# A change to a kernel

A Trainium2 kernel in Tile for eight cores. Each change is traced through the code before it is run; then its result is given, and at the end why.

## The inputs

From the reference program:

~~~python
D_MODEL = 2048
BATCH = 1
SEQ = 512
DEPTH = 1
CHUNK = 64
W_A = D_MODEL // 2
W_B = D_MODEL // 2
D_MIX = W_A + W_B
H_A = 8
D_K = W_A // H_A
D_V = W_A // H_A
CONV_WIDTH = 31
N_IN = 4 * W_A + 3 * W_B
EPS = 1e-6
LB_FLOOR = 1e-30
kernel_name = "hgrn2_conformer_hybrid_trunk"
_drawn_inputs = setup_float32
def setup_float32(seed: int = 0) -> dict:
    key = jax.random.key(0)
    ks = jax.random.split(key, 12)
    f32 = jnp.float32
    x = jax.random.normal(ks[0], (BATCH, SEQ, D_MODEL), f32)
    pre_norm_g = 1.0 + 0.05 * jax.random.normal(ks[1], (DEPTH, D_MODEL), f32)
    post_norm_g = 1.0 + 0.05 * jax.random.normal(ks[2], (DEPTH, D_MODEL), f32)
    w_in = jax.random.normal(ks[3], (DEPTH, D_MODEL, N_IN), f32) * D_MODEL ** -0.5
    lb_logits = 0.5 * jax.random.normal(ks[4], (DEPTH, W_A), f32)
    hg_norm_g = 1.0 + 0.05 * jax.random.normal(ks[5], (DEPTH, D_V), f32)
    dw_kernel = jax.random.normal(ks[6], (DEPTH, CONV_WIDTH, W_B), f32) * CONV_WIDTH ** -0.5
    dw_bias = 0.02 * jax.random.normal(ks[7], (DEPTH, W_B), f32)
    conv_ln_g = 1.0 + 0.05 * jax.random.normal(ks[8], (DEPTH, W_B), f32)
    conv_ln_b = 0.02 * jax.random.normal(ks[9], (DEPTH, W_B), f32)
    w_out = jax.random.normal(ks[10], (DEPTH, D_MIX, D_MODEL), f32) * D_MIX ** -0.5
    return {"x": x, "pre_norm_g": pre_norm_g, "post_norm_g": post_norm_g, "w_in": w_in,
            "lb_logits": lb_logits, "hg_norm_g": hg_norm_g, "dw_kernel": dw_kernel,
            "dw_bias": dw_bias, "conv_ln_g": conv_ln_g, "conv_ln_b": conv_ln_b, "w_out": w_out}
def setup_float32(seed=0):
    import zlib
    import numpy as np
    out = dict(_drawn_inputs(seed))
    spreads = {}
    factors = {'dw_bias': 3.836, 'conv_ln_g': 2.777, 'conv_ln_b': 7.651}
    for name, (base, spread) in spreads.items():
        noise = np.random.default_rng([zlib.crc32(name.encode()), seed]).standard_normal(out[name].shape)
        drawn = base * np.exp(spread * noise) if base else spread * noise
        out[name] = __import__('jax').numpy.asarray(drawn.astype(out[name].dtype))
    for name, factor in factors.items():
        out[name] = (out[name] * factor).astype(out[name].dtype)
    return out
def setup_inputs():
    return {k: jnp.asarray(v).astype(jnp.bfloat16) for k, v in setup_float32(0).items()}
~~~

## The kernel

This version passes the check below.

~~~python
import numpy as np
import ml_dtypes
import concourse.bass as bass
import concourse.tile as tile
from concourse import mybir
from concourse.libnrt import CoreAddress, get_dma_mask_from_physical
from concourse.replica_groups import logical_to_physical_core_id
F32 = mybir.dt.float32
BF = mybir.dt.bfloat16
U16 = mybir.dt.uint16
ALU = mybir.AluOpType
ACT = mybir.ActivationFunctionType
AX = mybir.AxisListType
P = 128
T = 512
D = 2048
KT = D // P
NTT = T // P
DS = D // 8
TAPS = 31
EPS = 1e-6
LB_FLOOR = 1e-30
CL = 192
LEVELS = [1, 2, 4, 8, 16, 32, 64]
GROUPS = [list(range(8))]
G_Q, G_F, G_V, G_GA, G_U, G_UG, G_GB = range(7)
R_LB, R_HG, R_DB, R_LG, R_LBI, R_DW, R_ALL = 0, 1, 2, 3, 4, 5, 36
NTB = 8
AW = T + 4 * (NTB - 1)
def input_shard_spec():
    ax = ("core_a", "core_b", "hbm")
    return {
        "lb_logits": (None, ax),
        "dw_kernel": (None, None, ax),
        "dw_bias": (None, ax),
        "conv_ln_g": (None, ax),
        "conv_ln_b": (None, ax),
        "post_norm_g": (None, ax),
        "w_out": (None, None, ax),
    }
C_MASK, C_ONE2, C_I4, C_ALL = 0, 448, 456, 488
def _const_tables():
    s = np.arange(P)[:, None]
    masks = []
    for m in LEVELS:
        nb = P // (2 * m)
        t = np.concatenate([np.arange(j * 2 * m + m, j * 2 * m + 2 * m) for j in range(nb)])[None, :]
        masks.append(((s // (2 * m)) == (t // (2 * m))) & ((s % (2 * m)) < m))
    masks = np.concatenate(masks, axis=1).astype(np.float32)
    one2 = np.zeros((P, 8), np.float32)
    one2[:, 0] = 1.0
    one2[:, 3] = 1.0
    one2[:, 4] = 1.0 / P
    i4 = np.tile(np.eye(32, dtype=np.float32), (4, 1))
    cb = np.concatenate([masks, one2, i4], axis=1).astype(ml_dtypes.bfloat16)
    return cb
def kernel(tc: tile.TileContext, ins: dict, outs: list) -> None:
    nc = tc.nc
    out = outs[0]
    x = ins["x"][0]
    w_in = ins["w_in"][0]
    w_out = ins["w_out"][0]
    pid = nc.partition_id()
    cb_np = _const_tables()
    cb_d = nc.inline_tensor(cb_np, name="cbtab")
    ET = mybir.EngineType
    from contextlib import ExitStack
    with ExitStack() as es:
        const = es.enter_context(tc.sbuf_pool(name="const", bufs=1))
        big = es.enter_context(tc.sbuf_pool(name="big", bufs=1))
        wk = es.enter_context(tc.sbuf_pool(name="wk", bufs=2))
        pp = es.enter_context(tc.psum_pool(name="pp", bufs=1))
        pt = es.enter_context(tc.psum_pool(name="pt", bufs=3))
        py = es.enter_context(tc.psum_pool(name="py", bufs=4))
        es.enter_context(tc.manual_schedule(
            engines={ET.PE, ET.DVE, ET.Activation, ET.Pool, ET.SP}))
        V, A, G, PE = nc.vector, nc.scalar, nc.gpsimd, nc.tensor
        wg = {g: big.tile([P, KT, P], BF, name=f"w{g}") for g in range(7)}
        wo = big.tile([P, KT, DS], BF, name="wo")
        ident_t = const.tile([P, P], BF, name="ident")
        ident = ident_t[:]
        gvec = const.tile([KT, P], BF, name="gvec")
        vec = const.tile([R_ALL, P], BF, name="vec")
        cb = const.tile([P, C_ALL], BF, name="cb")
        gpost = const.tile([P, DS], BF, name="gpost")
        def load_w(g, k0_=0, k1_=KT):
            nc.sync.dma_start(
                out=wg[g][:, k0_:k1_, :],
                in_=w_in[k0_ * P:k1_ * P, bass.ds(pid * P + g * 1024, P)].rearrange("(k p) n -> p k n", p=P))
        xf = big.tile([P, NTT, D], BF, name="xf")
        def xs(i):
            return xf[:, i, bass.ds(pid * DS, DS)]
        def load_x(h0, h1):
            nc.sync.dma_start(out=xf[:, :, h0 * DS:h1 * DS], in_=x[:, h0 * DS:h1 * DS].rearrange("(i p) n -> p i n", p=P))
        for h in range(3):
            load_x(h, h + 1)
        for c in range(4):
            if c < 3:
                load_w(G_F, 4 * c, 4 * c + 4)
            for h in ((3, 4), (5, 6), (7,), ())[c]:
                load_x(h, h + 1)
        load_w(G_F, 12, 14)
        load_w(G_F, 14, 16)
        load_w(G_UG, 0, 4)
        load_w(G_UG, 4, 8)
        nc.sync.dma_start(out=cb[:], in_=cb_d[:, :])
        load_w(G_UG, 8, 12)
        load_w(G_UG, 12, 16)
        A.dma_start(out=gvec[:], in_=ins["pre_norm_g"].rearrange("a (k p) -> (a k) p", p=P))
        A.preload_act_table_set("sigmoid_and_others")
        def load_rest():
            for k in range(0, KT, 4):
                load_w(G_U, k, k + 4)
            for g in (G_Q, G_V, G_GA, G_GB):
                load_w(g)
            nc.sync.dma_start(out=wo[:], in_=w_out.rearrange("(k p) n -> p k n", p=P))
            nc.sync.dma_start(out=gpost[:], in_=ins["post_norm_g"][:, :].to_broadcast([P, DS]))
        ones = const.tile([P, P], BF, name="ones")
        V.memset(ones[:], 1.0)
        G.affine_select(ident, ones[:], [[1, P]], ALU.is_equal, 0.0, base=0, channel_multiplier=-1)
        G.dma_start(out=vec[R_LB:R_LB + 1, :], in_=ins["lb_logits"][:, :])
        G.dma_start(out=vec[R_DW:R_DW + TAPS, :], in_=ins["dw_kernel"][0])
        G.dma_start(out=vec[R_HG:R_HG + 1, :], in_=ins["hg_norm_g"][:, :])
        G.dma_start(out=vec[R_LBI:R_LBI + 1, :], in_=ins["conv_ln_b"][:, :])
        G.dma_start(out=vec[R_DB:R_DB + 1, :], in_=ins["dw_bias"][:, :])
        G.dma_start(out=vec[R_LG:R_LG + 1, :], in_=ins["conv_ln_g"][:, :])
        negh = const.tile([P, 4], F32, name="negh")
        G.memset(negh[:], -0.5)
        epst = const.tile([P, 1], F32, name="epst")
        G.memset(epst[:], EPS)
        euler = const.tile([P, 1], F32, name="euler")
        G.memset(euler[:], float(np.e))
        wps = pp.tile([P, T], F32, name="wps", tag="pp")
        for r in range(23):
            PE.matmul(wps[:, 0:P], lhsT=ones[:], rhs=ones[:], start=True, stop=True)
        hTk = [big.tile([P, T], BF, name=f"hT{k}") for k in range(KT)]
        ssall = big.tile([P, 8, NTT], F32, name="ssall")
        shall = big.tile([P, 8, 2 * NTT], F32, name="shall")
        mxa = [big.tile([P, 8, n], BF, name=f"mxa{h}") for h, n in enumerate((256, P, P))]
        mxb = [big.tile([P, 8, 256], BF, name=f"mxb{h}") for h in range(2)]
        ssq = [big.tile([P, 8, 1 + i // 3], F32, name=f"ssq{i}") for i in range(NTT)]
        fin = [big.tile([P, 8, DS], BF, name=f"fin{i}") for i in range(NTT)]
        cc = es.enter_context(tc.collective(
            replica_groups=GROUPS, shared_outs=[t[:] for t in [ssall, shall] + mxa + mxb + ssq + fin], sems=21))
        sem_i = [0]
        def gather(dst, src, pattern):
            s_ = cc.sems[sem_i[0]]
            sem_i[0] += 1
            inc = cc.remote_dma_broadcast_einops(dst[:], src, remote_sem=s_, repeat=pattern)
            cc.wait_inc(s_, inc, acquire=[dst[:]])
        gt = const.tile([P, KT], F32, name="gt")
        vt = const.tile([P, R_ALL], F32, name="vt")
        vtb = const.tile([P, TAPS], BF, name="vtb")
        lbt = const.tile([P, 6], F32, name="lbt")
        lg = vt[:, R_LB:R_LB + 1]
        oml = lbt[:, 4:5]
        lbf = lbt[:, 5:6]
        kbs = [big.tile([P, T], BF, name=f"kb{li}") for li in range(7)]
        st = wk.tile([P, NTT], F32, name="st", bufs=1)
        rs = wk.tile([P, NTT], F32, name="rs", bufs=1)
        rv = wk.tile([P, NTT], F32, name="rv", bufs=1)
        def hT(k):
            return hTk[k][:]
        def clear_kb(lo, hi):
            for li in range(lo, hi):
                G.memset(kbs[li][:], 0.0)
        apad = big.tile([P, AW + 4], BF, name="apad")
        G.memset(apad[:, 0:TAPS - 1], 0.0)
        G.memset(apad[:, T + TAPS - 1:], 0.0)
        wsh = const.tile([P, 4, NTB], BF, name="wsh")
        G.memset(wsh[:], 0.0)
        clear_kb(0, 7)
        fps = py.tile([P, T], F32, name="fps", tag="py")
        js = wk.tile([P, NTT, DS], BF, name="js", bufs=1)
        def pair_in(h):
            tps = []
            for k in (2 * h, 2 * h + 1):
                pool, tag = ((pt, "pt"), (pp, "pp"))[k % 4 == 3]
                ps = pool.tile([P, T], BF, name="tp", tag=tag)
                for i in range(NTT):
                    PE.transpose(ps[:, i * P:(i + 1) * P], xf[:, i, k * P:(k + 1) * P], ident)
                tps.append(ps)
            if h == 0:
                gps = py.tile([P, KT], BF, name="gps", tag="py")
                PE.transpose(gps[:], gvec[:], ident_t[0:KT, 0:KT])
                V.tensor_copy(gt[:], gps[:])
            for k, ps in zip((2 * h, 2 * h + 1), tps):
                if k % 2 == (h == 7):
                    V.tensor_scalar(hTk[k][:], ps[:], gt[:, k:k + 1], None, ALU.mult)
                else:
                    A.mul(hTk[k][:], ps[:], gt[:, k:k + 1])
        def pair_f(h):
            for k in (2 * h, 2 * h + 1) if h < 7 else (14, 15):
                PE.matmul(fps[:], lhsT=wg[G_F][:, k, :], rhs=hT(k), start=(k == 0), stop=(k == KT - 1))
        def squares():
            for i in range(NTT):
                if i % 2 == 0:
                    A.activation(js[:, i, :], xs(i), ACT.Square, accum_out=st[:, i:i + 1])
                else:
                    V.scalar_tensor_tensor(js[:, i, :], xs(i), 1.0, xs(i), ALU.mult, ALU.mult,
                                           accum_out=st[:, i:i + 1])
            gather(ssall, st[:], "R p f -> S p R f")
            G.memset(wg[G_U][:, :, 0:1], 0.0)
            load_rest()
        erep = const.tile([P, 4, 4, 32], BF, name="erep")
        def constants1():
            vps = pt.tile([P, R_ALL], BF, name="vps", tag="pt")
            PE.transpose(vps[:], vec[:], ident_t[0:R_ALL, 0:R_ALL])
            V.tensor_copy(vt[:], vps[:])
            V.tensor_copy(vtb[:], vps[:, R_DW:R_ALL])
            V.tensor_tensor(out=lbt[:, 0:1], in0=lg, in1=lg, op=ALU.max)
            V.tensor_tensor(out=lbt[:, 0:1], in0=lg, in1=lbt[:, 0:1], op=ALU.subtract)
            G.tensor_tensor(out=lbt[:, 1:2], in0=euler[:], in1=lbt[:, 0:1], op=ALU.pow)
            V.tensor_copy(erep[:], ident.rearrange("p (g c) -> p g c", g=4).unsqueeze(2).to_broadcast([P, 4, 4, 32]))
        def constants2():
            tps = pt.tile([P, 4, TAPS], F32, name="tps", tag="pt")
            for g in range(4):
                PE.matmul(tps[:, g, :], lhsT=erep[:, g, :, :].rearrange("p j c -> p (j c)"),
                          rhs=vtb[:], start=True, stop=True)
            for j in range(4):
                nb = len(range(j, TAPS, 4))
                V.tensor_copy(wsh[32 * j:32 * j + 32, :, 0:nb], tps[32 * j:32 * j + 32, :, j::4])
            V.reciprocal(lbt[:, 2:3], lbt[:, 1:2])
            V.tensor_tensor(out=lbt[:, 1:2], in0=lbt[:, 1:2], in1=lbt[:, 2:3], op=ALU.mult)
            V.tensor_tensor(out=lbt[:, 3:4], in0=lbt[:, 1:2], in1=lbt[:, 1:2], op=ALU.subtract)
            V.tensor_scalar(oml, lbt[:, 3:4], -1.0, 1.0, ALU.mult, ALU.add)
            V.tensor_scalar(lbf, lbt[:, 3:4], LB_FLOOR, None, ALU.max)
        pair_in(0)
        pair_in(1)
        pair_in(2)
        for h in range(6):
            pair_f(h)
            if h == 1:
                constants1()
            if h % 2:
                for q in ((3, 4), (5, 6), (7,))[h // 2]:
                    pair_in(q)
        squares()
        maskx = big.tile([P, 7, NTT, 64], BF, name="maskx")
        A.copy(maskx[:], cb[:, C_MASK:C_MASK + 448].rearrange("p (l j) -> p l j", l=7)
                      .unsqueeze(2).to_broadcast([P, 7, NTT, 64]))
        pair_f(6)
        pair_f(7)
        def project(g, pool, tag):
            ps = pool.tile([P, T], F32, name="pj", tag=tag)
            for k in range(KT):
                PE.matmul(ps[:], lhsT=wg[g][:, k, :], rhs=hT(k), start=(k == 0), stop=(k == KT - 1))
            return ps
        V.tensor_reduce(rv[:], ssall[:].rearrange("p r f -> p f r"), axis=AX.X, op=ALU.add)
        V.tensor_scalar(rv[:], rv[:], 1.0 / D, EPS, ALU.mult, ALU.add)
        G.tensor_tensor(out=rs[:], in0=rv[:], in1=negh[:], op=ALU.pow)
        dgr = wk.tile([P, NTT, P], BF, name="dgr", bufs=1)
        for i in range(NTT):
            V.tensor_scalar(dgr[:, i, :], ident, rs[:, i:i + 1], None, ALU.mult)
        constants2()
        ugps = py.tile([P, T], F32, name="ugps", tag="py")
        for k in range(14):
            PE.matmul(ugps[:], lhsT=wg[G_UG][:, k, :], rhs=hT(k), start=(k == 0), stop=False)
        rps = pt.tile([P, T], F32, name="rps", tag="pt")
        for i in range(NTT):
            PE.matmul(rps[:, i * P:(i + 1) * P], lhsT=ones[:], rhs=dgr[:, i, :], start=True, stop=True)
        rsb = wk.tile([P, T], F32, name="rsb", bufs=1)
        V.tensor_copy(rsb[:], rps[:])
        zf = wk.tile([P, T], F32, name="zf", bufs=1)
        wd = big.tile([P, 4, NTB, 32], BF, name="wd")
        for g in range(4):
            G.tensor_tensor(
                out=wd[:, g, :, :], in0=cb[:, C_I4:C_I4 + 32].unsqueeze(1).to_broadcast([P, NTB, 32]),
                in1=wsh[:, g, :].unsqueeze(2).to_broadcast([P, NTB, 32]), op=ALU.mult)
        sf = wk.tile([P, T], F32, name="sf", bufs=1)
        snf = wk.tile([P, T], F32, name="snf", bufs=1)
        Km = wk.tile([P, T], F32, name="Km", bufs=1)
        f = wk.tile([P, T], F32, name="f", bufs=1)
        k0 = wk.tile([P, T], BF, name="k0", bufs=1)
        for k in range(14, KT):
            PE.matmul(ugps[:], lhsT=wg[G_UG][:, k, :], rhs=hT(k), start=False, stop=(k == KT - 1))
        sug = wk.tile([P, T], F32, name="sug", bufs=1)
        tots = [f]
        def key_level(li):
            m = LEVELS[li]
            nb = T // (2 * m)
            tv = tots[-1][:].rearrange("p (b two) -> p b two", two=2)
            kv = Km[:].rearrange("p (b two m) -> p b two m", two=2, m=m)
            kbv = kbs[li][:].rearrange("p (b two m) -> p b two m", two=2, m=m)
            G.tensor_copy(kbv[:, :, 0, :], kv[:, :, 0, :])
            ntot = wk.tile([P, nb], F32, name=f"tot{li}", bufs=1)
            V.tensor_tensor(out=ntot[:], in0=tv[:, :, 0], in1=tv[:, :, 1], op=ALU.mult)
            V.tensor_tensor(out=kv[:, :, 0, :], in0=kv[:, :, 0, :],
                            in1=tv[:, :, 1:2].to_broadcast([P, nb, m]), op=ALU.mult)
            tots.append(ntot)
        V.tensor_tensor(out=zf[:], in0=fps[:], in1=rsb[:], op=ALU.mult)
        A.activation(snf[:], zf[:], ACT.Sigmoid, scale=-1.0)
        A.activation(sf[:], zf[:], ACT.Sigmoid)
        V.tensor_tensor(out=sug[:], in0=ugps[:], in1=rsb[:], op=ALU.mult)
        A.activation(sug[:], sug[:], ACT.Sigmoid)
        V.tensor_scalar(Km[:], snf[:], oml, None, ALU.mult)
        V.tensor_scalar(f[:], sf[:], oml, lbf, ALU.mult, ALU.add)
        A.copy(k0[:], Km[:])
        key_level(0)
        V.tensor_tensor(out=sug[:], in0=sug[:], in1=rsb[:], op=ALU.mult)
        key_level(1)
        ps = project(G_U, pp, "pp")
        V.tensor_tensor(out=apad[:, TAPS - 1:T + TAPS - 1], in0=ps[:], in1=sug[:], op=ALU.mult)
        key_level(2)
        acv = big.tile([P, 4, AW], BF, name="acv")
        for j in range(4):
            for g in range(4):
                o_, i_ = acv[32 * j:32 * j + 32, g, :], apad[32 * g:32 * g + 32, j:j + AW]
                if g == 3:
                    A.copy(o_, i_)
                elif g == 2:
                    G.tensor_copy(o_, i_)
                else:
                    V.tensor_copy(o_, i_)
        key_level(3)
        qps = project(G_Q, py, "py")
        cps = py.tile([P, T], F32, name="cps", tag="py")
        for b in range(NTB):
            for g in range(4):
                PE.matmul(cps[32 * g:32 * g + 32, :], lhsT=wd[:, g, b, :], rhs=acv[:, g, 4 * b:4 * b + T],
                          start=(b == 0), stop=(b == NTB - 1))
        scale = float(P) ** -0.5
        q0 = wk.tile([P, T], BF, name="q0", bufs=1)
        Qm = wk.tile([P, T], F32, name="Qm", bufs=1)
        V.scalar_tensor_tensor(q0[:], qps[:], scale, rsb[:], ALU.mult, ALU.mult)
        V.tensor_tensor(out=Qm[:], in0=q0[:], in1=f[:], op=ALU.mult)
        key_level(4)
        yb = big.tile([P, T], BF, name="yb")
        ysq = wk.tile([P, T], BF, name="ysq", bufs=1)
        shl = big.tile([P, 2, NTT], F32, name="shl")
        S = big.tile([P, T], BF, name="S")
        vps4 = pp.tile([P, NTT, P], F32, name="vps4", tag="pp")
        def values(n0, n1):
            for n in range(n0, n1):
                i, k = divmod(n, KT)
                PE.matmul(vps4[:, i, :], lhsT=hT(k)[:, i * P:(i + 1) * P], rhs=wg[G_V][:, k, :],
                          start=(k == 0), stop=(k == KT - 1))
        def merge(li, lps):
            m = LEVELS[li]
            sv = S[:].rearrange("p (b two m) -> p b two m", two=2, m=m)
            mk = maskx[:, li, :, :].rearrange("p c j -> p (c j)").bitcast(U16).rearrange("p (b m) -> p b m", m=m)
            V.copy_predicated(sv[:, :, 1, :], mk,
                              lps[:].rearrange("p c j -> p (c j)").rearrange("p (b m) -> p b m", m=m))
        gbps = py.tile([P, T], F32, name="gbps", tag="py")
        def gate(ps, g, k0_, k1_):
            for k in range(k0_, k1_):
                PE.matmul(ps[:], lhsT=wg[g][:, k, :], rhs=hT(k), start=(k == 0), stop=(k == KT - 1))
        def fill(li):
            values(min(16 * li, 64), min(16 * li + 16, 64))
            gate(gbps, G_GB, *((0, 0), (0, 0), (0, 0), (0, 0), (0, 5), (5, 10), (10, 15))[li])
        kf = wk.tile([P, T], BF, name="kf", bufs=1)
        qf = wk.tile([P, T], BF, name="qf", bufs=1)
        vsb = big.tile([P, NTT, P], BF, name="vsb")
        kn = wk.tile([P, 3, P], BF, name="kn", bufs=1)
        ybt = wk.tile([P, NTT, P], BF, name="ybt", bufs=1)
        st1 = wk.tile([P, 3, P], F32, name="st1", bufs=1)
        stb = wk.tile([P, 3, P], BF, name="stb", bufs=1)
        lv = wk.tile([P, 6, NTT], F32, name="lv", bufs=1)
        ynt = wk.tile([P, NTT, P], BF, name="ynt", bufs=1)
        yn = wk.tile([P, T], BF, name="yn", bufs=1)
        sy = wk.tile([P, T], BF, name="sy", bufs=1)
        prev = None
        for li, m in enumerate(LEVELS):
            nb = T // (2 * m)
            qv = Qm[:].rearrange("p (b two m) -> p b two m", two=2, m=m)
            tv = tots[li][:].rearrange("p (b two) -> p b two", two=2)
            qb = wk.tile([P, T // 2], BF, name=f"qb{li}", bufs=1)
            A.copy(qb[:].rearrange("p (b m) -> p b m", m=m), qv[:, :, 1, :])
            if li == 0:
                A.activation(yb[:], cps[:], ACT.Identity, bias=vt[:, R_DB:R_DB + 1])
            if li == 1:
                A.activation(ysq[:], cps[:], ACT.Square, bias=vt[:, R_DB:R_DB + 1])
            V.tensor_tensor(out=qv[:, :, 1, :], in0=qv[:, :, 1, :],
                            in1=tv[:, :, 0:1].to_broadcast([P, nb, m]), op=ALU.mult)
            if li == 1:
                V.tensor_tensor(out=S[:].rearrange("p (c t) -> p c t", c=NTT), in0=dps[:],
                                in1=ident.unsqueeze(1).to_broadcast([P, NTT, P]), op=ALU.mult)
            if prev is not None:
                merge(li - 1, prev)
            if li < 2:
                key_level(5 + li)
            if li == 2:
                G.tensor_copy(kf[:], Km[:])
            fill(li)
            if li == 0:
                dps = pt.tile([P, NTT, P], F32, name="dps", tag="pt")
                for c in range(NTT):
                    PE.matmul(dps[:, c, :], lhsT=k0[:, c * P:(c + 1) * P], rhs=q0[:, c * P:(c + 1) * P],
                              start=True, stop=True)
            if li == 6:
                A.copy(stb[:], st1[:])
                ynp = pt.tile([P, NTT, P], BF, name="ynp", tag="pt")
                for i in range(NTT):
                    PE.transpose(ynp[:, i, :], ynt[:, i, :], ident)
                gate(gbps, G_GB, 15, 16)
            lps = pt.tile([P, NTT, 64], F32, name="lps", tag="pt")
            for c in range(NTT):
                PE.matmul(lps[:, c, :], lhsT=kbs[li][:, c * P:(c + 1) * P],
                          rhs=qb[:, c * 64:(c + 1) * 64], start=True, stop=True)
            prev = lps
            if li == 1:
                sps = pt.tile([P, 2, NTT], F32, name="sps", tag="pt")
                for u, src in enumerate((yb, ysq)):
                    for i in range(NTT):
                        PE.matmul(sps[:, u, i:i + 1], lhsT=src[:, i * P:(i + 1) * P], rhs=cb[:, C_ONE2:C_ONE2 + 1],
                                  start=True, stop=True)
                A.copy(shl[:], sps[:])
                gather(shall, shl[:].rearrange("p a b -> p (a b)"), "R p f -> S p R f")
            if li == 2:
                ytp = pt.tile([P, NTT, P], BF, name="ytp", tag="pt")
                for i in range(NTT):
                    PE.transpose(ytp[:, i, :], yb[:, i * P:(i + 1) * P], ident)
                A.copy(ybt[:], ytp[:])
            if li == 3:
                kn_ps = pt.tile([P, 3, P], BF, name="kn_ps", tag="pt")
                for c in range(3):
                    PE.transpose(kn_ps[:, c, :], kf[:, c * P:(c + 1) * P], ident)
                A.copy(kn[:], kn_ps[:])
            if li == 3:
                lvs = lv[:, 0:2, :].rearrange("p a b -> p (a b)")
                V.tensor_reduce(lvs, shall[:].rearrange("p r f -> p f r"), axis=AX.X, op=ALU.add)
                V.tensor_scalar(lv[:, 0, :], lv[:, 0, :], -1.0 / 1024, None, ALU.mult)
                V.tensor_scalar(lv[:, 1, :], lv[:, 1, :], 1.0 / 1024, None, ALU.mult)
                V.tensor_tensor(out=lv[:, 2, :], in0=lv[:, 0, :], in1=lv[:, 0, :], op=ALU.mult)
                V.tensor_tensor(out=lv[:, 2, :], in0=lv[:, 1, :], in1=lv[:, 2, :], op=ALU.subtract)
                V.tensor_scalar(lv[:, 2, :], lv[:, 2, :], 0.0, EPS, ALU.max, ALU.add)
                G.tensor_tensor(out=lv[:, 3, :], in0=lv[:, 2, :], in1=negh[:], op=ALU.pow)
                G.tensor_tensor(out=lv[:, 4, :], in0=lv[:, 0, :], in1=lv[:, 3, :], op=ALU.mult)
            if li == 4:
                V.tensor_tensor(out=vsb[:], in0=vps4[:], in1=rs[:].unsqueeze(2).to_broadcast([P, NTT, P]), op=ALU.mult)
            if li == 5:
                ups = pt.tile([P, 3, P], F32, name="ups", tag="pt")
                for c in range(3):
                    PE.matmul(ups[:, c, :], lhsT=kn[:, c, :], rhs=vsb[:, c, :], start=True, stop=True)
                V.tensor_copy(st1[:, 0, :], ups[:, 0, :])
                V.scalar_tensor_tensor(st1[:, 1, :], st1[:, 0, :], tots[-1][:, 1:2], ups[:, 1, :], ALU.mult, ALU.add)
                V.scalar_tensor_tensor(st1[:, 2, :], st1[:, 1, :], tots[-1][:, 2:3], ups[:, 2, :], ALU.mult, ALU.add)
                for i in range(NTT):
                    A.activation(ynt[:, i, :], ybt[:, i, :], ACT.Identity, scale=lv[:, 3, i:i + 1],
                                 bias=lv[:, 4, i:i + 1])
            if li == 6:
                G.tensor_copy(qf[:], Qm[:])
                ynf = ynp[:].rearrange("p c t -> p (c t)")
                A.activation(sy[:], ynf, ACT.Sigmoid, scale=vt[:, R_LG:R_LG + 1], bias=vt[:, R_LBI:R_LBI + 1])
        A.activation(yn[:], ynf, ACT.Identity, scale=vt[:, R_LG:R_LG + 1], bias=vt[:, R_LBI:R_LBI + 1])
        merge(6, prev)
        zgb = wk.tile([P, T], BF, name="zgb", bufs=1)
        sgb = wk.tile([P, T], BF, name="sgb", bufs=1)
        V.tensor_tensor(out=zgb[:], in0=gbps[:], in1=rsb[:], op=ALU.mult)
        gaps = [pp.tile([P, 256], F32, name="gaps0", tag="pp"), pt.tile([P, 256], F32, name="gaps1", tag="pt")]
        def gate_half(h, k0_, k1_):
            for k in range(k0_, k1_):
                PE.matmul(gaps[h][:], lhsT=wg[G_GA][:, k, :], rhs=hT(k)[:, h * 256:(h + 1) * 256],
                          start=(k == 0), stop=(k == KT - 1))
        gate_half(0, 0, 7)
        ops = py.tile([P, T], F32, name="ops", tag="py")
        for c in range(NTT):
            sl = slice(c * P, (c + 1) * P)
            PE.matmul(ops[:, sl], lhsT=vsb[:, c, :], rhs=S[:, sl], start=True, stop=(c == 0))
            if c:
                PE.matmul(ops[:, sl], lhsT=stb[:, c - 1, :], rhs=qf[:, sl], start=False, stop=True)
        osq = wk.tile([P, T], BF, name="osq", bufs=1)
        A.activation(osq[:], ops[:], ACT.Square)
        A.activation(sgb[:], zgb[:], ACT.Sigmoid)
        osb = wk.tile([P, T], BF, name="osb", bufs=1)
        A.mul(osb[:], ops[:], vt[:, R_HG:R_HG + 1])
        V.tensor_tensor(out=yn[:], in0=yn[:], in1=sy[:], op=ALU.mult)
        V.tensor_tensor(out=yn[:], in0=zgb[:], in1=yn[:], op=ALU.mult)
        mixb = [big.tile([P, 256], BF, name=f"mixb{h}") for h in range(2)]
        mixa = [big.tile([P, 256], BF, name=f"mixa{h}") for h in range(2)]
        half = [slice(0, 256), slice(256, 512)]
        gate_half(0, 7, 13)
        oms = pt.tile([P, NTT], F32, name="oms", tag="pt")
        for i in range(NTT):
            PE.matmul(oms[:, i:i + 1], lhsT=osq[:, i * P:(i + 1) * P], rhs=cb[:, C_ONE2 + 4:C_ONE2 + 5],
                      start=True, stop=True)
        orr = wk.tile([P, 2 * NTT], F32, name="orr", bufs=1)
        V.tensor_scalar(orr[:, 0:4], oms[:], EPS, None, ALU.add)
        G.tensor_tensor(out=orr[:, 4:6], in0=orr[:, 0:2], in1=negh[:, 0:2], op=ALU.pow)
        def mix_b(h):
            V.tensor_tensor(out=mixb[h][:], in0=yn[:, half[h]], in1=sgb[:, half[h]], op=ALU.mult)
        mix_b(0)
        gather(mxb[0], mixb[0][:], "R p f -> S p R f")
        G.tensor_tensor(out=orr[:, 6:8], in0=orr[:, 2:4], in1=negh[:, 2:4], op=ALU.pow)
        gate_half(0, 13, 16)
        zga = wk.tile([P, T], BF, name="zga", bufs=1)
        sga = wk.tile([P, T], BF, name="sga", bufs=1)
        odg = wk.tile([P, NTT, P], BF, name="odg", bufs=1)
        rbc = []
        def onorm_rows(h):
            pool, tag = ((pt, "pt"), (pp, "pp"))[h]
            rb = pool.tile([P, 256], F32, name="rbc", tag=tag)
            for u in range(2):
                PE.matmul(rb[:, u * P:(u + 1) * P], lhsT=ones[:], rhs=odg[:, 2 * h + u, :], start=True, stop=True)
            rbc.append(rb)
        def gate_out(h):
            V.tensor_tensor(out=zga[:, half[h]], in0=gaps[h][:], in1=rsb[:, half[h]], op=ALU.mult)
            A.activation(sga[:, half[h]], zga[:, half[h]], ACT.Sigmoid)
        zo = wk.tile([P, T], BF, name="zo", bufs=1)
        def mix_out(h):
            V.tensor_tensor(out=mixa[h][:], in0=zo[:, half[h]], in1=rbc[h][:], op=ALU.mult)
            if h == 0:
                gather(mxa[0], mixa[0][:], "R p f -> S p R f")
            else:
                gather(mxa[1], mixa[1][:, 0:P], "R p f -> S p R f")
        def normed(h):
            V.tensor_tensor(out=zo[:, half[h]], in0=zga[:, half[h]], in1=osb[:, half[h]], op=ALU.mult)
        def gated(h):
            V.tensor_tensor(out=zo[:, half[h]], in0=zo[:, half[h]], in1=sga[:, half[h]], op=ALU.mult)
        gate_out(0)
        for i in (0, 1):
            V.tensor_scalar(odg[:, i, :], ident, orr[:, 4 + i:5 + i], None, ALU.mult)
        normed(0)
        gated(0)
        for i in (2, 3):
            A.mul(odg[:, i, :], ident, orr[:, 4 + i:5 + i])
        gate_half(1, 0, 8)
        onorm_rows(0)
        mix_out(0)
        mix_b(1)
        gather(mxb[1], mixb[1][:], "R p f -> S p R f")
        gate_half(1, 8, 16)
        onorm_rows(1)
        gate_out(1)
        normed(1)
        gated(1)
        mix_out(1)
        A.preload_act_table_set("abs_reciprocal_sqrt_and_small")
        yps = [py.tile([P, DS], F32, name=f"yps{i}", tag="py") for i in range(NTT)]
        y3r = pt.tile([P, DS - CL], F32, name="y3r", tag="pt")
        def y_half(i, src, o, first):
            at, c = src[i // 2], (i % 2) * P
            if src is mxa and i >= 2:
                at, c = mxa[i - 1], 0
            for dst, cols in (((yps[i][:], slice(0, DS)),) if i < 3 else
                              ((yps[3][:, 0:CL], slice(0, CL)), (y3r[:], slice(CL, DS)))):
                for k in range(8):
                    PE.matmul(dst, lhsT=at[:, k, c:c + P],
                              rhs=wo[:, o + k, cols], start=(first and k == 0), stop=(not first and k == 7))
        sq = [wk.tile([P, 1 + i // 3], F32, name=f"sq{i}", bufs=1) for i in range(NTT)]
        jq = wk.tile([P, DS], BF, name="jq")
        rr = wk.tile([P, 4, 3], F32, name="rr", bufs=1)
        yg = [wk.tile([P, DS], F32, name=f"yg{i}", bufs=1) for i in range(NTT)]
        def squares(i):
            if i < 3:
                A.activation(jq[:], yps[i][:], ACT.Square, accum_out=sq[i][:])
            else:
                A.activation(jq[:, 0:CL], yps[3][:, 0:CL], ACT.Square, accum_out=sq[3][:, 0:1])
                A.activation(jq[:, CL:], y3r[:], ACT.Square, accum_out=sq[3][:, 1:2])
            s_ = cc.sems[sem_i[0]]
            sem_i[0] += 1
            inc = cc.remote_dma_broadcast_einops(ssq[i][:], sq[i][:], remote_sem=s_, repeat="R p f -> S p R f",
                                                 local_sem=cc.sems[19])
            cc.wait_inc(s_, inc, acquire=[ssq[i][:]])
        def scaled(i):
            if i < 3:
                V.tensor_tensor(out=yg[i][:], in0=yps[i][:], in1=gpost[:], op=ALU.mult)
            else:
                V.tensor_tensor(out=yg[3][:, 0:CL], in0=yps[3][:, 0:CL], in1=gpost[:, 0:CL], op=ALU.mult)
                V.tensor_tensor(out=yg[3][:, CL:], in0=y3r[:], in1=gpost[:, CL:], op=ALU.mult)
        fsem = cc.sems[11:19]
        SPLIT = (0, 1, 2, 3)
        arrivals = {}
        for i in range(NTT):
            for u in range(2):
                arrivals[i, u] = fsem[len(set(arrivals.values()))] if u == 0 or i in SPLIT else arrivals[i, 0]
        def ship(i, last=False):
            for arm in tc.SwitchCoreId([ET.Pool]):
                rank = arm.logical % 8
                if not rank:
                    continue
                dst = logical_to_physical_core_id(arm.logical - rank, arm.node_id_4)
                to = CoreAddress.from_physical(dst)
                mask = get_dma_mask_from_physical(int(arm) % P, dst)
                cc.remote_dma(fin[i][:, rank, :], fin[i][:, 0, :], remote_sem=arrivals[i, rank // 4], pid=to.pnc,
                              routing_id=to.rid, dma_engine_mask=mask, local_sem=cc.sems[20])
                if last:
                    cc.wait_inc(cc.sems[20], NTT * mask.bit_count(),
                                acquire_for_writing=[t[:, 0, :] for t in fin], block_collective=True)
        def store():
            for arm in tc.SwitchCoreId([ET.Pool, ET.SP]):
                base = arm.logical
                if base % 8:
                    continue
                me = logical_to_physical_core_id(base, arm.node_id_4)
                def arrive(i, r0, r1):
                    inc = sum(get_dma_mask_from_physical(logical_to_physical_core_id(base + r, arm.node_id_4),
                                                         me).bit_count() for r in range(r0, r1))
                    cc.wait_inc(arrivals[i, r0 // 4], inc, acquire=[fin[i][:, r0:r1, :]])
                for i in range(NTT):
                    cuts = ((0, 4), (4, 5), (5, 6), (6, 8)) if i == 0 else ((0, 4), (4, 8))
                    if i not in SPLIT:
                        arrive(i, 1, 8)
                    for r0, r1 in cuts:
                        if i in SPLIT and r0 in (0, 4):
                            arrive(i, max(r0, 1), r0 + 4)
                        nc.sync.dma_start(out=out[0, i * P:(i + 1) * P, r0 * DS:r1 * DS],
                                          in_=fin[i][:, r0:r1, :].rearrange("p r n -> p (r n)"))
        def total(i):
            V.tensor_reduce(rr[:, i, 0:1], ssq[i][:].rearrange("p r f -> p (r f)"), axis=AX.X, op=ALU.add)
            A.activation(rr[:, i, 2:3], rr[:, i, 0:1], ACT.Abs_reciprocal_sqrt, scale=1.0 / D, bias=epst[:])
        def finish(i):
            V.scalar_tensor_tensor(fin[i][:, 0, :], yg[i][:], rr[:, i, 2:3], xs(i), ALU.mult, ALU.add)
        for i in range(2):
            y_half(i, mxb, 8, True)
        y_half(0, mxa, 0, False)
        squares(0)
        gather(mxa[2], mixa[1][:, P:], "R p f -> S p R f")
        scaled(0)
        y_half(1, mxa, 0, False)
        squares(1)
        total(0)
        scaled(1)
        finish(0)
        ship(0)
        total(1)
        finish(1)
        y_half(2, mxb, 8, True)
        y_half(2, mxa, 0, False)
        squares(2)
        ship(1)
        scaled(2)
        total(2)
        finish(2)
        ship(2)
        y_half(3, mxb, 8, True)
        y_half(3, mxa, 0, False)
        squares(3)
        scaled(3)
        total(3)
        finish(3)
        ship(3, last=True)
        store()
        cc.wait_inc(cc.sems[19], 4 * nc.gpsimd.remote_dma_broadcast_local_sem_inc,
                    acquire_for_writing=[t[:] for t in sq], block_collective=True)
~~~

## The check

Each version is built for the chip and then run in the instruction-level simulator with its race detector on. The run must end, and the outputs must be finite and agree with the reference within bounds. A version can fail by a data race, a semaphore race, a deadlock, NaN or inf, wrong values, a read of memory that it has not written, or a refusal by the build. The simulator fills memory that was never written with NaN and refuses most reads of bytes that still belong to an earlier tile. Tile gives a tile its slot at its first write; tiles of one tag take their slots in the order in which the code first writes them, while other ready work may be reordered; a deadlock over slots is found when the kernel is built.

## Change 1, to the kernel above

~~~diff
--- before.py
+++ after.py
@@ -577,6 +577,8 @@
                 if last:
                     cc.wait_inc(cc.sems[20], NTT * mask.bit_count(),
                                 acquire_for_writing=[t[:, 0, :] for t in fin], block_collective=True)
+        def own(i):
+            nc.sync.dma_start(out=out[0, i * P:(i + 1) * P, 0:DS], in_=fin[i][:, 0, :])
         def store():
             for arm in tc.SwitchCoreId([ET.Pool, ET.SP]):
                 base = arm.logical
@@ -588,11 +590,11 @@
                                                          me).bit_count() for r in range(r0, r1))
                     cc.wait_inc(arrivals[i, r0 // 4], inc, acquire=[fin[i][:, r0:r1, :]])
                 for i in range(NTT):
-                    cuts = ((0, 4), (4, 5), (5, 6), (6, 8)) if i == 0 else ((0, 4), (4, 8))
+                    cuts = ((1, 4), (4, 5), (5, 6), (6, 8)) if i == 0 else ((int(i == 1), 4), (4, 8))
                     if i not in SPLIT:
                         arrive(i, 1, 8)
                     for r0, r1 in cuts:
-                        if i in SPLIT and r0 in (0, 4):
+                        if i in SPLIT and r0 in (0, 1, 4):
                             arrive(i, max(r0, 1), r0 + 4)
                         nc.sync.dma_start(out=out[0, i * P:(i + 1) * P, r0 * DS:r1 * DS],
                                           in_=fin[i][:, r0:r1, :].rearrange("p r n -> p (r n)"))
@@ -608,13 +610,15 @@
         gather(mxa[2], mixa[1][:, P:], "R p f -> S p R f")
         scaled(0)
         y_half(1, mxa, 0, False)
+        total(0)
         squares(1)
-        total(0)
+        finish(0)
         scaled(1)
-        finish(0)
+        own(0)
         ship(0)
         total(1)
         finish(1)
+        own(1)
         y_half(2, mxb, 8, True)
         y_half(2, mxa, 0, False)
         squares(2)
~~~

### Trace

1. The diff in order:
   - Hunk 1 adds `own(i)`, a DMA on the SP queue from `fin[i][:, 0, :]` (128 x 256 bf16) to columns 0:256 of row block i of `out`.
   - Hunk 2 changes `cuts`: for i = 0 the first cut becomes (1, 4), for i = 1 it becomes (1, 4), and for i = 2, 3 it stays (0, 4). The test before `arrive` becomes `r0 in (0, 1, 4)`. Touched are the semaphores in `arrivals`, the slots of `fin` and the columns of `out`.
   - Hunk 3 moves `total(0)` ahead of `squares(1)` and `finish(0)` ahead of `scaled(1)`, and places `own(0)` before `ship(0)` and `own(1)` after `finish(1)`. It touches `rr`, `ssq[0]`, `yg[0]` and `fin`.

2. `own`: the source is `fin[i][:, 0, :]`, written by `finish(i)`, whose call precedes `own(i)` in both places. It is SBUF to DRAM with matching 128 x 256 shapes, so a plain SP DMA is legal. `ship(i)` also reads slot 0, and two reads do not conflict. No later line rewrites `fin[i][:, 0, :]`. The source is closed by `finish(0)` standing before `own(0)`.

3. `own` has no core test, whereas `store` has `if base % 8: continue`. Do eight cores then write columns 0:256 of one tensor? That depends on whether `outs[0]` is one buffer per core, and the deciding lines are left out. On rank 0 the columns 0:256 hold the right slice, because rank 0's `xs` and `wo` cover columns 0:256.

4. Column coverage on rank 0: block 0 gets `own` 0:256, then cuts 1:4, 4:5, 5:6, 6:8. Block 1 gets `own`, then 1:4 and 4:8. Blocks 2 and 3 get 0:4 and 4:8. All eight slots are covered once, with no overlap on this core.

5. The waits come next. The call is `arrive(i, max(r0, 1), r0 + 4)`. Previously r0 = 0 gave `arrive(0, 1, 4)`. Now i = 0 has r0 = 1, so the call becomes `arrive(0, 1, 5)`. The sum `for r in range(r0, r1)` runs over ranks 1, 2, 3 and 4. The wait is on `arrivals[i, r0 // 4]`, which is `arrivals[0, 0]`, with `acquire` on `fin[0][:, 1:5, :]`.

6. Who increments `arrivals[0, 0]`? In `ship`, each sending rank names `remote_sem=arrivals[i, rank // 4]`. Ranks 1, 2, 3 give index 0; ranks 4, 5, 6, 7 give index 1. Are the two entries perhaps one semaphore? `SPLIT = (0, 1, 2, 3)` contains 0, so the condition `u == 0 or i in SPLIT` assigns a fresh one each time: (0,0) takes `fsem[0]` = sems[11], (0,1) takes `fsem[1]` = sems[12], and so on to (3,1) with `fsem[7]` = sems[18]. They are distinct.

7. So sems[11] receives the mask bit counts of ranks 1 to 3, once each, since `ship(0)` is called once. The wait demands those plus rank 4's bit count. Rank 4's contribution lands in sems[12]. Can anything else raise sems[11]? The `gather` and `squares` calls take sems by `sem_i`: ssall, shall, mxb[0], mxa[0], mxb[1], mxa[1], ssq[0], mxa[2], ssq[1], ssq[2], ssq[3] are 11 calls, indices 0 to 10. The local semaphores are 19 and 20. Nothing else reaches index 11, so the wait falls short by rank 4's count, which is positive for a transfer that moves data.

8. The same for i = 1: `arrive(1, 1, 5)` waits on sems[13] with rank 4's share going to sems[14]. For i = 2: r0 = 0 gives `arrive(2, 1, 4)`, which matches. The second cuts give `arrive(i, 4, 8)`, which match ranks 4 to 7. For i = 0, r0 = 5 and 6 are skipped. Only the (1, 4) cuts are broken.

9. The moved compute: `total(0)` reads `ssq[0]`, filled after `squares(0)`, which is still earlier. `finish(0)` reads `yg[0]` from `scaled(0)` and `rr` from `total(0)`, both earlier. On ACT, `squares(1)` now queues behind `total(0)`, which needs every core's `squares(0)`; those precede it on every core. No cycle arises here.

10. Ranking: step 7 is certain on every schedule. Rank 0's first arrival wait in `store` cannot be met, so the first remaining store of block 0 never issues and the run never ends. The doubt of step 3 rests on unseen lines and ranks lower. The forecast is a hang at `arrive(0, 1, 5)`.

Verdict before the run: it deadlocks (chance of passing: 3 in 100).

### Result

The version deadlocked.

~~~text
concourse.bass_interp.DeadlockException: Deadlock detected!
 Core 0 deadlocked waiting for Sem97 (barrier_Pool_Activation_PE_DVE_SP_release), sem=0 is_ge 1 in instruction I-15784
 Core 0 deadlocked waiting for Sem112 (collective_11_88), sem=48 is_ge 56 in instruction I-19446
~~~

## Trying a fix

Step 7 found this fault: `arrive(0, 1, 5)` counts ranks 1 to 4 on `arrivals[0, 0]`, while rank 4 signals `arrivals[0, 1]`. The message fits: core 0's Sem112 stands at 48, likely three ranks' 16, and the wait asks 56, likely 8 more for rank 4. Step 8 gives block 1's same slip.

~~~diff
--- before.py
+++ after.py
@@ -596,5 +596,5 @@
                     for r0, r1 in cuts:
                         if i in SPLIT and r0 in (0, 1, 4):
-                            arrive(i, max(r0, 1), r0 + 4)
+                            arrive(i, max(r0, 1), 4 * (r0 // 4) + 4)
                         nc.sync.dma_start(out=out[0, i * P:(i + 1) * P, r0 * DS:r1 * DS],
                                           in_=fin[i][:, r0:r1, :].rearrange("p r n -> p (r n)"))
~~~

Starts 0 and 1 now both give `arrive(i, 1, 4)`, and start 4 gives `arrive(i, 4, 8)`, so every announced count equals what `ship` sends, in blocks 0 and 1 alike. The acquired slots still cover each cut, except slot 0 in blocks 2 and 3, which `finish(i)` writes. What remains is `own` running on all eight cores: harmless if each core has its own `out`, a race or a wrong slice if they share one. The reordered `total(0)` and `finish(0)` keep their inputs earlier. Chance of passing: 85 in 100.

The patched version passed the check.

The pass confirms that the rounded end closes the shortage for block 0, and the same edit mends block 1; it says nothing of a chip, where the patched version was not run. The patch cures the fault: it adds no order and gives up no part of the change. `own`, the shorter cuts and the moved `total(0)` and `finish(0)` all stay, though no run tested each alone. The rank counts in the cause rest on masks that are not printed, and it says likely.

## Why change 1 failed

The rule comes from the code: a wait may announce only what the senders add to that semaphore, and `ship` groups ranks by `rank // 4`. Before the change the tested starts were only 0 and 4, each the first slot of its group, so `r0 + 4` was also the group's end. A start inside a group breaks that. By the same arithmetic a chip would hang too (not run).

The trace in hindsight. The forecast of a deadlock was right, and steps 5 to 7 decided it. Recounted: seven `gather` calls and four `squares(i)` broadcasts use indices 0 to 10, and `fsem` covers 11 to 18, so nothing else could make up the missing count.

One refinement to step 10: `cc.wait_inc` itself executes nothing here, so what is held is the `(1, 4)` store, whose source lies in the acquired slots of `fin[0]`.

Step 3 rested on left-out lines, namely whether `outs[0]` is one buffer per core. The patched version keeps `own` without a core test, so the check does not object to it; that settles nothing about the chip. Step 9's reordering is also in the patched version, which ended without a cycle. The shortage for i = 1 was not reported and follows from the code alone.

To carry over. When a loop's start index is changed and an end is computed from that start, recompute the range for the new start and compare the announced count with the ranks whose `remote_sem` is that same semaphore.
